# A change to a kernel

A Trainium2 kernel in raw Bass. Each change is traced through the code before it is run; then its result is given, and at the end why.

## The inputs

From the reference program:

~~~python
D_MODEL = 2048
BATCH = 1
SEQ = 256
DEPTH = 2
N_A_LAYERS = DEPTH // 2
N_B_LAYERS = DEPTH - N_A_LAYERS
SSM_WIDTH = D_MODEL // 2
SSM_GROUP = 16
SSM_GROUPS = SSM_WIDTH // SSM_GROUP
SSM_STATE = 64
DT_MIN = 0.001
DT_MAX = 0.1
N_HEADS = 16
HEAD_DIM = 128
N_KV_HEADS = 4
HEADS_PER_KV = N_HEADS // N_KV_HEADS
ATTN_WIDTH = N_HEADS * HEAD_DIM
KV_WIDTH = N_KV_HEADS * HEAD_DIM
N_BRANCH = 3
CMP_BLOCK = 32
CMP_STRIDE = 16
SEL_BLOCK = 64
N_SELECT = 16
WINDOW = 512
Q_BLOCK = 64
B_IN_WIDTH = ATTN_WIDTH * (1 + N_BRANCH) + N_BRANCH * N_HEADS
LN_EPS = 1e-5
DEEPNORM_ALPHA = (2 * DEPTH) ** 0.25
DEEPNORM_BETA = (8 * DEPTH) ** -0.25
MASK_VALUE = -1e30
FORCE_SCORE = 1e6
N_RET_HEADS = D_MODEL // (2 * HEAD_DIM)
N_NA_HEADS = D_MODEL // (2 * HEAD_DIM)
N_DIFF_HEADS = D_MODEL // (2 * HEAD_DIM)
N_X_HEADS = 4
X_HEAD_DIM = 128
N_MEM = 256
GRID_W = 64
NA_WIN_ROWS = 8
NA_WIN_COLS = 16
RET_CHUNK = 128
ATTN_BLOCK = 128
FFN_HIDDEN = -((-8 * D_MODEL) // (3 * 256)) * 256
def setup_inputs(seed=0):
    out = dict(first_inputs(seed))
    for name, value in second_inputs(seed + 1).items():
        if name != "x":
            out[name + "_2"] = value
    return out
def setup_inputs(seed=0):
    import zlib
    import numpy as np
    out = dict(_drawn_inputs(seed))
    spreads = {}
    factors = {'a_lam_re': 64.0,
     'a_lam_im': 48.056,
     'a_log_dt': 50.376,
     'a_b_re': 64.0,
     'a_b_im': 64.0,
     'a_c_re': 64.0,
     'a_c_im': 64.0,
     'a_b_glu': 8.0,
     'cmp_pos_k': 8.0,
     'cmp_pos_v': 8.0,
     'norm_xattn_g_2': 8.0,
     'norm_mem_g_2': 8.0,
     'norm_ffn_g_2': 2.766,
     'ret_out_g_2': 5.851,
     'na_q_g_2': 8.0,
     'na_k_g_2': 8.0,
     'na_rpb_2': 3.428,
     'diff_q_g_2': 7.781,
     'diff_k_g_2': 5.177,
     'lambda_k2_2': 3.317,
     'diff_out_g_2': 5.717,
     'xq_g_2': 8.0,
     'xk_g_2': 8.0}
    for name, (base, spread) in spreads.items():
        noise = np.random.default_rng([zlib.crc32(name.encode()), seed]).standard_normal(out[name].shape)
        drawn = base * np.exp(spread * noise) if base else spread * noise
        out[name] = jnp.asarray(drawn.astype(out[name].dtype))
    for name, factor in factors.items():
        out[name] = (out[name] * factor).astype(out[name].dtype)
    return out
~~~

## The kernel

This version passes the check below. Parts that the changes do not touch are left out, as marked.

~~~python
import math
from itertools import chain as join
from contextlib import ExitStack
import numpy as np
import concourse.bass as bass
from concourse import mybir
F32 = mybir.dt.float32
F32R = mybir.dt.float32r
ALU = mybir.AluOpType
ACT = mybir.ActivationFunctionType
AX_X = mybir.AxisListType.X
P = 128
D = 2048
T = 256
MT = T // P
FT = D // P
# ... lines 17 to 20 left out
COLS = 512
# ... lines 22 to 24 left out
NH = 16
DH = 128
KVH = 4
# ... lines 28 to 36 left out
XH = 4
# ... lines 38 to 40 left out
DEPTH = 2
# ... lines 42 to 52 left out
def alternate(steps, blocks=None, counts=()):
    for k, _ in enumerate(steps):
        for _ in range(counts[k] if k < len(counts) else 0):
            next(blocks)
# ... lines 57 to 61 left out
        self.eng, self.sem, self.n = eng, sem, 0
    def add(self, ins):
        ins.then_inc(self.sem, 1)
        self.n += 1
    def settle(self):
        self.eng.wait_ge(self.sem, self.n)
class Dense:
    def __init__(self, plan, src, kt, cols, blocks, chunks, style, iters=1, hidden=False, joined=False):
        self.src, self.kt, self.cols, self.blocks, self.style = src, kt, cols, blocks, style
        self.iters, self.body, self.hidden = iters, chunks // iters, hidden
# ... lines 72 to 79 left out
    def pair(self, c):
        return (self.chunk0 + c) % 2
# ... lines 82 to 87 left out
    def pair_uses(self, i, c):
        return i * (self.body // 2) + (self.chunk0 + c) // 2
class Loose:
    def __init__(self, plan, blocks):
        self.block0, self.blocks = plan["blocks"], blocks
        plan["blocks"] += blocks
def program(nc, a, out):
    ctx = ExitStack()
    with ctx:
        def sb(name, *shape, dt=F32):
            return ctx.enter_context(nc.sbuf_tensor(name, list(shape), dt))
        def ps(name, *shape):
            return ctx.enter_context(nc.psum_tensor(name, list(shape), F32))
        def sem(name):
            return ctx.enter_context(nc.semaphore(name))
        ring = sb("ring", P, SLOTS, SLOT)
        xtok = sb("xtok", P, MT, D)
# ... lines 105 to 107 left out
        actH, actL = act2[:, :, 0, :], act2[:, :, 1, :]
# ... lines 109 to 127 left out
        ident = sb("ident", P, P)
# ... lines 129 to 140 left out
        col_mask = sb("col_mask", P, GRID)
# ... lines 142 to 148 stand in the diff
        gates = sb("gates", P, MT, NGATE)
# ... lines 150 to 155 left out
        row_factor = spare[:, 0:T]
        rpb_pad = sb("rpb_pad", H8 * RPB_R, P)
        mark = sb("mark", P, 1)
        stats = sb("stats", P, MT, 24)
        moments = sb("moments", P, MT, 2)
        mean_sq = sb("mean_sq", P, MT)
        root = sb("root", P, MT)
        rstd = sb("rstd", P, MT)
# ... lines 164 to 171 left out
        psB = ps("psB", P, 512)
        psC = ps("psC", P, 512)
        turn_banks = [psA[:, 0, :], psA[:, 1, :], psB[:, :], psC[:, :]]
        def area(at, *shape):
            n = int(np.prod(shape))
            v = arena[:, at:at + n]
            if len(shape) == 2:
                return v.rearrange("p (a b) -> p a b", a=shape[0])
            if len(shape) == 3:
# ... lines 181 to 187 stand in the diff
        s5_work = [[area(6144 + 2048 * k + 512 * c, 2, T) for c in range(4)] for k in range(2)]
        b_raw, bbar_t = area(6144, 2, 512), area(7168, 512)
        turned_bc = [area(10240, 4, P), spare[:, :].rearrange("p (a b) -> p a b", a=4)]
# ... lines 191 to 197 stand in the diff
        kwT = area(3584, KVH, T)
        v_slc = area(4608, MT, 512)
# ... lines 200 to 204 left out
        rqT, rkT, rgT = (area(2048 * k, H8, T) for k in range(3))
# ... lines 206 to 214 left out
        A_RE, A_IM, A_DT, A_D, A_BGLU = 0, 32, 64, 96, 104
# ... lines 216 to 221 stand in the diff
        left_out, silu_done = sem("left_halves_out"), sem("hidden_silu_done")
# ... lines 223 to 225 left out
        ldt_landed, b_landed, ln_landed = sem("ldt_landed"), sem("b_landed"), sem("ln_landed")
# ... lines 227 to 230 left out
        cols_turned, cols_copied = sem("cols_turned"), sem("cols_copied")
        stats_ready = sem("row_statistics_ready")
# ... lines 233 to 240 stand in the diff
        act_h, act_l = sem("activation_highs_made"), sem("activation_lows_made")
# ... lines 242 to 277 left out
        def feat(w, first, tiles, iters=1, joined=True):
# ... lines 279 to 283 left out
        def tok(w, first, chunks, blocks, iters=1, k0=0, hidden=False):
# ... lines 285 to 294 left out
        kv_cmp = [feat(a["kv_w"], 4 * k, KVH) for k in range(2)]
# ... lines 296 to 306 left out
        ab_rq, ab_rk = feat(w_ab, 0, 8, 2), feat(w_ab, 8, 8, 2)
        ab_rv = tok(w_ab, 4, 2, 4)
        ab_nq, ab_nk, ab_nv = feat(w_ab, 32, 8, 2), feat(w_ab, 40, 8, 2), tok(w_ab, 12, 2, 4)
        ab_rg = feat(w_ab, 24, 8, 2, joined=False)
        ab_out = tok(a["w_out_ab_2"][0], 0, 4, 4, 2)
        layers = []
# ... lines 313 to 326 left out
        c_q, c_k = feat(a["w_in_c_2"][0], 0, NH, 4), feat(a["w_in_c_2"][0], NH, NH, 4)
        c_v = tok(a["w_in_c_2"][0], 8, 4, 4, 2)
        c_out = tok(a["w_out_c_2"][0], 0, 4, 4, 2)
        layers.append(tail(1))
        def attn(q, k, K, v, mode, bias=None, gate=None, first=True, last=True, halves=1, **more):
# ... lines 332 to 356 left out
        na = [attn(nqT[:, h, :], nkT[:, h, :], T, lambda t, o, h=h: nv[:, t, h * DH:(h + 1) * DH], "bias",
                   table[:, h, :].rearrange("p (q k) -> p q k", q=MT), fin="copy", to=nqT[:, h, :], q_head=h)
              for h in range(H8)]
# ... lines 360 to 379 left out
        norm_mem = [u for l in range(DEPTH) for u in pairs(mem_kT[:, l], XH, C_XK + l)]
# ... lines 381 to 390 left out
        for part in (norm_mem, norm_ret, norm_na, norm_x[0], norm_c, norm_do, norm_x[1]):
            for u in part:
                u["n"], u["s"] = n, spreads
                n += 1
# ... lines 395 to 409 stand in the diff
        def turn_bank(n):
            return mem_banks[n % 2] if n // 8 in TURN_MEM else turn_banks[n % IN_FLIGHT]
        def turn_room(n):
            return len(mem_banks) if n // 8 in TURN_MEM else IN_FLIGHT
        HALVES = 2 * SSM_TILES
        S5_FILL = [1] * 29 + [0, 1, 0]
# ... lines 416 to 422 stand in the diff
                return [(0, P, P), (1, T, T)]
            return [(m, m * T, u["K"]) for m in range(MT)]
        def await_chunks(eng, ph):
            for last in (ph.end - 2, ph.end - 1):
                eng.wait_ge(drained[last % 2], last // 2 + 1)
        def await_chunk(eng, ph, c):
            eng.wait_ge(drained[ph.pair(c)], (ph.chunk0 + c) // 2 + 1)
        def await_turn(eng, call):
            eng.wait_ge(turned_l, FT * (call + 1))
# ... lines 432 to 449 left out
        SPLITS = [(src, n, *into(H, L, first, n)) for src, n, H, L, first in (
# ... lines 451 to 456 left out
        rows = [
# ... lines 458 to 471 left out
            (rowsA[C_LAM + 2:C_LAM + 3, :], a["lambda_q2_2"]),
            (rowsA[C_LAM + 3:C_LAM + 4, :], a["lambda_k2_2"]),
# ... lines 474 to 479 stand in the diff
            (decay[:, 0, 8:16], a["ret_decay_bwd_2"].partition_broadcast(P).rearrange("p o h -> p (o h)")),
# ... lines 481 to 547 left out
        def _(pool):
# ... lines 549 to 625 left out
            def phase(q):
# ... lines 627 to 638 left out
                pool.tensor_tensor(cos, cos, sin, ALU.subtract).then_inc(phase_ready, 1)
# ... lines 640 to 645 left out
            for q in range(2, HALVES):
# ... lines 647 to 659 stand in the diff
                                   a[name][l:l + 1, :].partition_broadcast(P).rearrange("p o d -> p (o d)"))\
                        .then_inc(ln_landed, 16)
# ... lines 662 to 666 left out
# ... lines 667 to 673 stand in the diff
# ... lines 674 to 681 left out
# ... lines 682 to 688 stand in the diff
                for h in range(H8):
                    src = bass.AP(tensor=rpb_dram.tensor,
# ... lines 691 to 702 left out
        def _(pe):
            def turn(call, src, rms=None):
                for _ in turn_steps(call, src, rms):
                    pass
# ... lines 707 to 724 left out
            def turn_chunk(call, ph, i, c):
                j = i * ph.body + c
                pe.wait_ge(drained[ph.pair(c)], ph.pair_uses(i, c) + 1)
                for k in (2 * j, 2 * j + 1):
                    n = 8 * call + k
                    pe.wait_ge(turned_l, 2 * (n - turn_room(n) + 1))
                    bank = turn_bank(n)
                    for f in range(2):
                        for m in range(MT):
# ... lines 734 to 739 stand in the diff
                    .then_inc(row_spread, 1)
            def one_block(ph, i, c, b, turn_call=None, splits=(), hidden_before=None, late=None):
                xH, xL = inputs_at.get(id(ph), (actH, actL))
                if b == 0 and ph.chunk0 + c >= 2:
                    pe.wait_ge(drained[ph.pair(c)], ph.pair_uses(i, c))
                pair = acc[:, 2 * ph.pair(c):2 * ph.pair(c) + 2, :]
# ... lines 746 to 748 left out
                if ph.style == "tok":
# ... lines 750 to 754 left out
                    for t in range(ph.kt):
                        k = b * ph.kt + t
                        for m in range(MT):
                            rows = slice(m * P, (m + 1) * P)
                            for n, (x, w) in enumerate(((xH, high), (xH, low), (xL, high))):
                                ins = pe.matmul(pair[:, m, :], x[:, k, rows], w[:, t, :],
                                                start=k == 0 and n == 0, stop=k == last_k and n == 2)
# ... lines 762 to 769 stand in the diff
# ... lines 770 to 772 left out
                else:
                    for f in range(ph.cols // P):
                        dst = pair[:, 0, (b + f) * T:(b + f + 1) * T]
                        for t in range(ph.kt):
                            if turn_call is not None and i == 0 and c == 0 and b == 0:
                                pe.wait_ge(turned_l, FT * turn_call + t + 1)
# ... lines 779 to 783 left out
            def dense(ph, turn_call=None, splits=(), hidden_before=None):
                for i in range(ph.iters):
                    for c in range(ph.body):
                        for b in range(ph.blocks):
                            one_block(ph, i, c, b, turn_call, splits, hidden_before)
# ... lines 789 to 797 left out
            def block_steps(ph, turn_call=None, late=None):
                for i in range(ph.iters):
                    for c in range(ph.body):
                        for b in range(ph.blocks):
# ... lines 802 to 809 stand in the diff
                for _ in blocks:
                    pass
            def head_means(part):
# ... lines 813 to 890 left out
            pe.wait_ge(consts_landed, 16 * N_CONST)
            pe.wait_ge(s5_dt, 1)
# ... lines 893 to 899 stand in the diff
# ... lines 900 to 947 left out
            pe.wait_ge(cols_copied, 3)
# ... lines 949 to 954 left out
            next(items)
# ... lines 956 to 964 stand in the diff
            for s, (ph, src) in enumerate(zip(cmp_w1, (kcT, vcT))):
                for b in range(ph.blocks):
                    n = ph.block0 + b
                    pe.wait_ge(landed[n % SLOTS], 16 * (n // SLOTS + 1))
                    for j in range(16):
                        at = 16 * b + j
# ... lines 971 to 996 left out
            await_chunks(pe, b_q[0])
# ... lines 998 to 1005 stand in the diff
            def retention():
                for t in range(H8 + 1):
# ... lines 1008 to 1013 stand in the diff
# ... lines 1014 to 1038 left out
            await_chunks(pe, ab_nv)
            alternate(attend(na), block_steps(ab_rg), [1] * 8)
# ... lines 1041 to 1054 stand in the diff
                    if l == 0 and k == len(parts) - 1:
                        dense_turned(ffn_out, TURN_MIX[1], hidden_before=hidden_before)
# ... lines 1057 to 1063 stand in the diff
            alternate(attend(dif), blocks, [1] * 12)
# ... lines 1065 to 1068 left out
        def _(act):
            chain = Chain(act, act_step)
            def root_of_mean_square(call, eps):
                act.wait_ge(ms_ready, call + 1)
                act.activation(root[:, :], mean_sq[:, :], ACT.Sqrt, bias=consts[:, eps:eps + 1])\
                    .then_inc(root_ready, 1)
            def rms_rows(call, src):
                root_of_mean_square(call, 0)
                act.wait_ge(rstd_ready, call + 1)
                for k in range(2):
                    cols = slice(k * D // 2, (k + 1) * D // 2)
                    act.activation(hs[:, 1, cols], src[:, 1, cols], ACT.Identity, scale=rstd[:, 1:2])\
                        .then_inc(scaled[1], 1)
            def turn_out(call, gain=None):
                for _ in turn_steps(call, gain):
                    pass
            def turn_steps(call, gain=None):
                for n in range(8 * call, 8 * call + 8):
                    act.wait_ge(turned, n + 1)
                    for f in range(2):
                        bank = turn_bank(n)[:, f * T:(f + 1) * T]
                        k = 2 * (n - 8 * call) + f
                        scale = 1.0 if gain is None else colsB[:, gain + k:gain + k + 1]
# ... lines 1092 to 1097 stand in the diff
                    if ready is not None:
# ... lines 1099 to 1101 left out
            def split_weights(slot, split_slot, number, landings, first):
# ... lines 1103 to 1105 left out
                for k in range(2):
                    cols = slice(k * HALF, (k + 1) * HALF)
                    act.copy(wH[:, split_slot, cols], ring[:, slot, cols]).then_inc(h_made, 1)
# ... lines 1109 to 1119 left out
            def dense(ph, fn=None):
                for i in range(ph.iters):
                    for c in range(ph.body):
                        for b in range(ph.blocks):
                            one_block(ph, i, c, b, fn)
            def block_steps(ph, fn=None):
                for i in range(ph.iters):
                    for c in range(ph.body):
                        for b in range(ph.blocks):
                            one_block(ph, i, c, b, fn)
                            yield
# ... lines 1131 to 1137 left out
            def row_factors(rms):
                act.wait_ge(row_spread, DEFERRED.index(rms) + 1)
                act.copy(row_factor, psA[:, 0, 0:T]).then_inc(row_kept, 1)
            def turned_blocks(ph, dst, steps, rms):
                blocks = block_steps(ph, dst)
                next(blocks)
                next(steps)
                root_of_mean_square(rms, 0)
                next(blocks)
                row_factors(rms)
                for _ in blocks:
                    pass
# ... lines 1150 to 1175 left out
            def attend(part):
                for t in range(len(part) + 3):
# ... lines 1178 to 1186 left out
                    if 0 <= t - 1 < len(part):
# ... lines 1188 to 1194 left out
                        act.copy(probT[0:w, n % 2, 0:size], psB[0:w, 0:size]).then_inc(probT_ready, 1)
# ... lines 1196 to 1198 left out
            def small_numbers():
# ... lines 1200 to 1206 stand in the diff
                act.wait_ge(lg_abs, 1)
                chain.add(act.activation(decay[:, 2, :], decay[:, 2, :], ACT.Exp, scale=-1.0))
                chain.settle()
                act.activation(decay[:, 2, :], decay[:, 2, :], ACT.Ln, bias=consts[:, 3:4]).then_inc(lg_ln, 1)
# ... lines 1211 to 1274 left out
            def glu_gate(i, c, src):
                for f in range(2):
                    ft = 2 * c + f
                    ins = act.activation(glT[:, ft, :], src[:, f, :], ACT.Sigmoid,
                                         bias=colsA[:, A_BGLU + ft:A_BGLU + ft + 1])
# ... lines 1280 to 1284 left out
            await_chunks(act, kv_mem[1][1])
# ... lines 1286 to 1292 stand in the diff
            split_at(W1_BLOCKS.stop)
            for s in range(2):
                act.wait_ge(cmp_bias_ready, s + 1)
                act.activation(cmp_hid[:, s, :], psA[:, s, 0:KVH * NCMP], ACT.Gelu_apprx_tanh,
                               bias=cmp_bias[:, s:s + 1]).then_inc(cmp_hid_ready, 1)
            act.wait_ge(gate_w_landed, 16)
            act.copy(gateH[:, :, :], gate_w).then_inc(gate_h, 1)
# ... lines 1300 to 1321 left out
            act.wait_ge(branch_summed, 2 * NH)
# ... lines 1323 to 1336 stand in the diff
            for _ in range(8):
                next(blocks)
            act.wait_ge(ro_copied, H8)
# ... lines 1340 to 1347 stand in the diff
            split(S_NA)
            turns = turn_steps(TURN_XA[0], G_X)
            dense_turned(ab_out, turns)
            def tail_act(l, turns):
                xq, xo, parts = layers[l]
                turned_blocks(xq, xqT, turns, RMS_XA[l])
                await_chunks(act, xq)
# ... lines 1355 to 1410 left out
        def _(dve):
# ... lines 1412 to 1415 left out
            def mean_of_squares(centred):
                for m in range(MT):
                    chain.add(dve.bn_aggr(moments[:, m, :], stats[:, m, :]))
                chain.settle()
                mean, var = moments[:, :, 0:1].rearrange("p m o -> p (m o)"), \
                    moments[:, :, 1:2].rearrange("p m o -> p (m o)")
                if centred:
                    dve.tensor_copy(mean_sq[:, :], var).then_inc(ms_ready, 1)
                else:
                    chain.add(dve.tensor_tensor(mean_sq[:, :], mean, mean, ALU.mult))
                    chain.settle()
                    dve.tensor_tensor(mean_sq[:, :], mean_sq[:, :], var, ALU.add).then_inc(ms_ready, 1)
# ... lines 1428 to 1439 left out
            def row_diagonal(call):
                row_scale(call)
                dve.scalar_tensor_tensor(
                    out=probT[:, 0, 0:T].rearrange("p (m t) -> p m t", m=MT),
                    in0=ident[:, :].unsqueeze(1).to_broadcast([P, MT, P]), scalar=float(P),
                    in1=rstd[:, :].unsqueeze(2).to_broadcast([P, MT, P]), op0=ALU.mult, op1=ALU.mult)\
                    .then_inc(row_diag, 1)
# ... lines 1447 to 1450 left out
            def mean_squares(call, src, centred):
                if call in STATS_IN_DRAIN:
                    dve.wait_ge(stats_ready, (D // COLS) * (STATS_IN_DRAIN.index(call) + 1))
# ... lines 1454 to 1458 left out
                row_scale(call)
# ... lines 1460 to 1493 stand in the diff
                        scale = 1.0 if gain is None else colsB[:, gain + k:gain + k + 1]
                        dve.scalar_tensor_tensor(out=actL[:, k, :], in0=bank, scalar=scale,
                                                 in1=actH[:, k, :].bitcast(F32), op0=ALU.mult,
                                                 op1=ALU.subtract).then_inc(turned_l, 1)
# ... lines 1498 to 1531 left out
            def dense(ph, fn=None, then=None):
                for i in range(ph.iters):
                    for c in range(ph.body):
                        for b in range(ph.blocks):
                            one_block(ph, i, c, b, fn, then)
            def block_steps(ph, fn=None, rms=None):
                for i in range(ph.iters):
                    for c in range(ph.body):
                        for b in range(ph.blocks):
                            one_block(ph, i, c, b, fn, rms=rms if i == c == 0 and b == 1 else None)
                            yield
            def turned_blocks(ph, dst, steps, rms, last_stats):
                blocks = block_steps(ph, dst, rms)
                next(blocks)
                next(steps)
                for _ in last_stats:
                    pass
                row_means(rms)
                for _ in blocks:
                    pass
# ... lines 1552 to 1630 left out
                            ins = dve.scalar_tensor_tensor(out=s, in0=src, scalar=SCALE, in1=u["bias"],
                                                           op0=ALU.mult, op1=ALU.add)
# ... lines 1633 to 1650 left out
                            ins = dve.tensor_copy(u["to"], psC[:, :].rearrange("p (o t) -> p o t", o=2))
                        else:
                            ins = dve.tensor_copy(u["to"], psC[:, 0:T])
                        ins.then_inc(o_used, 1)
            def residual(ph, factor_, statistics=True, turns=None):
                def add(i, c, src):
                    x = xtok[:, :, bass.ts(i * ph.body + c, ph.cols)]
                    if ph.hidden:
                        for m in range(MT):
                            ins = dve.scalar_tensor_tensor(out=x[:, m, :], in0=src[:, m, :], scalar=rstd[:, m:m + 1],
                                                           in1=x[:, m, :], op0=ALU.mult, op1=ALU.add)
                        return ins
                    if factor_ == 1.0:
                        return dve.tensor_tensor(x, x, src, ALU.add)
                    return dve.scalar_tensor_tensor(out=x, in0=x, scalar=factor_, in1=src, op0=ALU.mult,
                                                    op1=ALU.add)
# ... lines 1667 to 1710 left out
            def keep(ph, dst):
                dense(ph, copy_to(ph, dst))
            def keep_steps(ph, dst):
                return block_steps(ph, copy_to(ph, dst))
# ... lines 1715 to 1717 left out
            dve.wait_ge(consts_landed, 16 * N_CONST)
            dve.tensor_copy(rowsA[64:96, :].rearrange("j (h p) -> j h p", h=2),
                            ldt2[64:96, :].unsqueeze(2).to_broadcast([32, 2, STATES])).then_inc(s5_dt, 1)
# ... lines 1721 to 1726 left out
            def V(k):
# ... lines 1728 to 1733 stand in the diff
# ... lines 1734 to 1872 left out
# ... lines 1873 to 1885 stand in the diff
            for s, ph in enumerate(cmp_w1):
# ... lines 1887 to 1890 left out
            dve.tensor_tensor(gateL[:, :, :], gate_w, gateH[:, :, :].bitcast(F32), ALU.subtract).then_inc(gate_l, 1)
# ... lines 1892 to 1908 left out
            alternate(attend(nsa_units), join(*(
                [block_steps(ph) for ph in b_z[0]] + [keep_steps(b_q[1], qT)] +
                [block_steps(ph) for ph in b_z[1]])), nsa_counts)
# ... lines 1912 to 1921 stand in the diff
                    chain.add(dve.tensor_scalar(d, later[:, :, :].rearrange("p m t -> p (m t)"),
                                                decay[:, 3, h:h + 1], None, ALU.mult))
                    chain.settle()
                    dve.scalar_tensor_tensor(out=d, in0=earlier[:, :, :].rearrange("p m t -> p (m t)"),
# ... lines 1926 to 1933 stand in the diff
# ... lines 1934 to 1956 left out
# ... lines 1957 to 1964 stand in the diff
# ... lines 1965 to 1968 left out
            def tail_dve(l, turns, last_stats):
                xq, xo, parts = layers[l]
                turned_blocks(xq, xqT, turns, RMS_XA[l], last_stats)
                await_chunks(dve, xq)
# ... lines 1973 to 2035 left out
# ... lines 2036 to 2042 stand in the diff
# ... lines 2043 to 2060 left out
~~~

## The check

Each version is built for the chip and then run in the instruction-level simulator with its race detector on. The run must end, and the outputs must be finite and agree with the reference within bounds. A version can fail by a data race, a semaphore race, a deadlock, NaN or inf, wrong values, a read of memory that it has not written, or a refusal by the build. The simulator fills memory that was never written with NaN and refuses most reads of bytes that still belong to an earlier tile.

## Change 1, to the kernel above

~~~diff
--- before.py
+++ after.py
@@ -142,7 +142,7 @@
         ldt2 = sb("ldt2", 96, 2)
         colsA = sb("colsA", P, P)
         colsB = sb("colsB", P, P)
-        colsC = sb("colsC", P, 64)
+        colsC = sb("colsC", P, P)
         consts = sb("consts", P, 5)
         decay = sb("decay", P, 4, 16)
         lam = sb("lam", P, 8)
@@ -181,7 +181,7 @@
                 return v.rearrange("p (a b c) -> p a b c", a=shape[0], b=shape[1])
             return v
         hs = area(10752, MT, D)
-        rowsA, rowsB, rowsC = area(8192, P), area(8320, P), area(8448, P)[0:64, :]
+        rowsA, rowsB, rowsC = area(8192, P), area(8320, P), area(8448, P)
         uT, zT5, glT = (area(2048 * k, 8, T) for k in range(3))
         gT = uT
         s5_sin, s5_cos = ([area(4096 + 1024 * k + 512 * c, 2, T) for k in range(2)] for c in range(2))
@@ -191,7 +191,8 @@
         wide_bc = mem_v[:, 1].rearrange("p m d -> p (m d)")[:, 0:512].rearrange("p (a b) -> p a b", a=4)
         bbar = score
         c_raw = probT
-        ln_rows = area(0, 2, D)
+        ln_rows = area(10752, 2, D)
+        ln_out = area(4608, 4, 2, T)
         kcT = area(0, KVH + 1, T)
         vcT = area(1280, KVH + 1, T)
         ksT = area(2560, KVH, T)
@@ -216,6 +217,7 @@
         (C_RET, C_NAQ, C_NAK, C_DQ, C_DK, C_DO, C_XQ, C_XK, C_LAM) = (
             112, 113, 114, 115, 116, 117, 119, 121, 123)
         G_MIX, G_X, G_MEM, G_FFN = 0, 32, 64, 96
+        C_LNG, C_LNB = 64, 96
         landed = [sem(f"weights_landed_{s}") for s in range(SLOTS)]
         blocks_done = sem("weight_blocks_done")
         drained = [sem(f"chunks_drained_{p}") for p in range(2)]
@@ -233,8 +235,8 @@
         row_diag, row_spread, row_kept = sem("row_diagonal_ready"), sem("row_factor_spread"), sem("row_factor_kept")
         ms_ready, root_ready, rstd_ready = sem("mean_square_ready"), sem("root_ready"), sem("rstd_ready")
         scaled = [sem(f"rows_scaled_{m}") for m in range(MT)]
-        ln_centred = sem("last_tile_centred")
-        ln_done = sem("layer_norm_done")
+        ln_centred, ln_filled, ln_high = sem("pieces_centred"), sem("layer_norm_tiles_filled"), sem("layer_norm_highs")
+        rq_scaled, rg_gated = sem("ret_queries_scaled"), sem("ret_gates_silu_done")
         turned = sem("tiles_turned")
         turned_h, turned_l = sem("turned_tiles_high"), sem("turned_tiles_low")
         h_made, l_made = sem("weight_highs_made"), sem("weight_lows_made")
@@ -395,15 +397,16 @@
                 spreads += not u["rows"]
         TURN_X, TURN_MEM, TURN_LN1, TURN_MIX, TURN_XA, TURN_FFN = 0, (1, 2), 3, (4, 7), (5, 8), (6, 9)
         RMS_MEM, LN1, LN2, RMS_MIX, RMS_XA, RMS_FFN = 0, 1, 2, (3, 6), (4, 7), (5, 8)
-        SCALED = {RMS_MEM: 1, RMS_MIX[0]: 2}
-        DEFERRED = [RMS_XA[0], RMS_FFN[0], RMS_MIX[1], RMS_XA[1], RMS_FFN[1]]
+        SCALED = {RMS_MEM: 1}
+        DEFERRED = [RMS_MIX[0], RMS_XA[0], RMS_FFN[0], RMS_MIX[1], RMS_XA[1], RMS_FFN[1]]
         LATE_TILE = FT // 2
         scaled_later = {id(ph) for l in range(DEPTH) for ph in
-                        (layers[l][0], *(x for pair in layers[l][2] for x in pair))} | {id(c_q), id(c_k), id(c_v)}
+                        (layers[l][0], *(x for pair in layers[l][2] for x in pair))} | {id(ph) for ph in (ab_rk, ab_rv, ab_nq, ab_nk, ab_nv, ab_rg, c_q, c_k, c_v)}
         inputs_at = {id(s5_glu): (geluH, geluL), id(ab_out): (hidH, outL), id(c_out): (hidL, outL)}
         for _, xo_, parts_ in layers:
             inputs_at[id(xo_)] = (xoH, xoL)
             inputs_at.update({id(ffn_out_): (hidH, hidL) for _, ffn_out_ in parts_})
+        TURN_LN = [TURN_LN1, TURN_MIX[0]]
         STATS_IN_DRAIN = [LN1, LN2, RMS_XA[0], RMS_FFN[0], RMS_MIX[1], RMS_XA[1], RMS_FFN[1]]
         IN_FLIGHT = len(turn_banks)
         mem_banks = [acc[:, 1, :], acc[:, 3, :]]
@@ -416,7 +419,6 @@
         MEM_FILL = [2, 2, 1, 1, 1, 1]
         def s5_pair(q):
             return q // 2, 2 * (q % 2)
-        LN_POOL = 3 * D // 4
         W1_BLOCKS = range(cmp_w1[0].block0, cmp_w1[1].block0 + cmp_w1[1].blocks)
         def spans(u):
             if "causal" in u:
@@ -474,6 +476,8 @@
             (rowsA[C_LAM + 4:C_LAM + 5, :], a["lambda_k2_2"]),
             (rowsC[0:BLOCK, :], a["cmp_pos_k"]),
             (rowsC[BLOCK:2 * BLOCK, :], a["cmp_pos_v"]),
+            (rowsC[C_LNG:C_LNG + 32, :], a["ln_g"].rearrange("l (j p) -> (l j) p", p=P)),
+            (rowsC[C_LNB:C_LNB + 32, :], a["ln_b"].rearrange("l (j p) -> (l j) p", p=P)),
             (w2[:, 0, :], a["cmp_w2_k"]),
             (w2[:, 1, :], a["cmp_w2_v"]),
             (decay[:, 0, 0:8], a["ret_decay_fwd_2"].partition_broadcast(P).rearrange("p o h -> p (o h)")),
@@ -647,13 +651,6 @@
                 phase(q)
                 if q % 2 == 1 and q < HALVES - 1:
                     widen((q + 1) // 2)
-            def layer_norm(l):
-                pool.wait_ge(ln_centred, l + 1)
-                pool.wait_ge(ln_landed, 32 * (l + 1))
-                x = xtok[:, MT - 1, 0:LN_POOL]
-                chain.add(pool.tensor_tensor(x, x, ln_rows[:, 0, 0:LN_POOL], ALU.mult))
-                chain.settle()
-                pool.tensor_tensor(x, x, ln_rows[:, 1, 0:LN_POOL], ALU.add).then_inc(ln_done, 1)
             def load_ln(l):
                 for k, name in enumerate(("ln_g", "ln_b")):
                     pool.dma_start(ln_rows[:, k, :],
@@ -667,7 +664,6 @@
             load_ln(0)
             pool.dma_start(gate_w, a["b_w_in"][0, :, NH * DH * (1 + BRANCHES):].rearrange(
                 "(t p) n -> p t n", p=P)).then_inc(gate_w_landed, 16)
-            layer_norm(0)
             for hh in range(2):
                 for r in range(1, BRANCHES):
                     for u in nsa[hh][r]:
@@ -682,7 +678,6 @@
             pool.tensor_scalar(later[:, :, :], later[:, :, :], 0.0, None, ALU.max).then_inc(lags_made, 1)
             pool.wait_ge(act_l, split_steps(S_NSA + 1))
             load_ln(1)
-            layer_norm(1)
             pool.wait_ge(pad_stored, 16)
             pool.wait_ge(ro_copied, H8)
             for r in range(ROWS):
@@ -734,6 +729,29 @@
                             ins = pe.transpose(bank[:, (f * MT + m) * P:(f * MT + m + 1) * P],
                                                xtok[:, m, (2 * k + f) * P:(2 * k + f + 1) * P], ident[:, :])
                     ins.then_inc(turned, 1)
+            def turn_piece(call, k):
+                n = 8 * call + k
+                if k % 2 == 0:
+                    pe.wait_ge(ln_centred, 8 * TURN_LN.index(call) + k + 2)
+                pe.wait_ge(turned_l, 2 * (n - turn_room(n) + 1))
+                bank = turn_bank(n)
+                for f in range(2):
+                    for m in range(MT):
+                        ins = pe.transpose(bank[:, (f * MT + m) * P:(f * MT + m + 1) * P],
+                                           xtok[:, m, (2 * k + f) * P:(2 * k + f + 1) * P], ident[:, :])
+                ins.then_inc(turned, 1)
+            def open_norm(call):
+                for k in range(IN_FLIGHT):
+                    turn_piece(call, k)
+                def late(t):
+                    if t % 2 == 0 and 0 < t <= FT // 2:
+                        turn_piece(call, IN_FLIGHT - 1 + t // 2)
+                return late
+            def late_chunk(call, ph):
+                def late(t):
+                    if t == LATE_TILE:
+                        turn_chunk(call, ph, ph.iters - 1, ph.body - 1)
+                return late
             def spread_rows(rms):
                 pe.wait_ge(row_diag, DEFERRED.index(rms) + 1)
                 pe.matmul(psA[:, 0, 0:T], mean_of[:, :], probT[:, 0, 0:T], start=True, stop=True)\
@@ -762,8 +780,8 @@
                 elif ph.joined:
                     bank = pair[:, b, :]
                     for t in range(ph.kt):
-                        if late is not None and t == LATE_TILE:
-                            turn_chunk(turn_call, late, late.iters - 1, late.body - 1)
+                        if late is not None:
+                            late(t)
                         if turn_call is not None and i == 0 and c == 0 and b == 0:
                             pe.wait_ge(turned_l, FT * turn_call + t + 1)
                         pe.matmul(bank.rearrange("p (h t) -> p h t", h=2), high[:, t, :], act2[:, t, :, :],
@@ -802,8 +820,8 @@
                             one_block(ph, i, c, b, turn_call if i == 0 else None,
                                       late=late if i == c == b == 0 else None)
                             yield
-            def turned_blocks(ph, call, rms, out_, after):
-                blocks = block_steps(ph, call, out_)
+            def turned_blocks(ph, call, rms, late, after):
+                blocks = block_steps(ph, call, late)
                 for _ in range(after):
                     next(blocks)
                 spread_rows(rms)
@@ -893,7 +911,7 @@
             await_turn(pe, TURN_X)
             pe.transpose(psA[:, 0, 0:P], rowsA[:, :], ident[:, :])
             pe.transpose(psA[:, 1, 0:P], rowsB[:, :], ident[:, :])
-            pe.transpose(psB[:, 0:64], rowsC[:, :], ident[0:64, 0:64]).then_inc(cols_turned, 1)
+            pe.transpose(psB[:, 0:P], rowsC[:, :], ident[:, :]).then_inc(cols_turned, 1)
             next(blocks)
             pe.wait_ge(lam_prod, 1)
             pe.wait_ge(masks_made, 1)
@@ -956,9 +974,8 @@
             pe.wait_ge(act_l, split_steps(S_GELU + 1))
             dense(s5_glu)
             dense(s5_out, splits=[S_GLU])
-            pe.wait_ge(ln_done, 2)
-            turn(TURN_LN1, xtok)
-            alternate(head_means(norm_mem), join(block_steps(kv_cmp[0], TURN_LN1), block_steps(kv_cmp[1])),
+            late = open_norm(TURN_LN1)
+            alternate(head_means(norm_mem), join(block_steps(kv_cmp[0], TURN_LN1, late), block_steps(kv_cmp[1])),
                       MEM_FILL)
             await_chunks(pe, kv_cmp[1])
             pe.wait_ge(pos_ready, 4)
@@ -998,8 +1015,8 @@
             alternate(attend(nsa_units), join(*(block_steps(ph) for ph in (*b_z[0], b_q[1], *b_z[1]))),
                       nsa_counts)
             dense(b_out, splits=[S_NSA])
-            turn(TURN_MIX[0], hs, RMS_MIX[0])
-            dense(ab_rq, TURN_MIX[0])
+            late = open_norm(TURN_MIX[0])
+            turned_blocks(ab_rq, TURN_MIX[0], RMS_MIX[0], late, 8)
             dense(ab_rk)
             dense(ab_rv)
             await_chunks(pe, ab_rv)
@@ -1008,6 +1025,8 @@
                     if t < H8:
                         if t >= 2:
                             pe.wait_ge(rs_decayed, t - 1)
+                        if t == 0:
+                            pe.wait_ge(rq_scaled, 2)
                         for m in range(MT):
                             ins = pe.matmul(psA[:, t % 2, m * T:(m + 1) * T], rkT[:, t, m * P:(m + 1) * P],
                                             rqT[:, t, :], start=True, stop=True)
@@ -1041,14 +1060,14 @@
             dense_turned(ab_out, TURN_XA[0], splits=[S_RET, S_NA])
             def tail_pe(l):
                 xq, xo, parts = layers[l]
-                turned_blocks(xq, TURN_XA[l], RMS_XA[l], (ab_out, c_out)[l], 2)
+                turned_blocks(xq, TURN_XA[l], RMS_XA[l], late_chunk(TURN_XA[l], (ab_out, c_out)[l]), 2)
                 alternate(head_means(norm_x[l]))
                 alternate(attend(xat[l]))
                 pe.wait_ge(act_l, split_steps(S_X[l] + 1))
                 dense_turned(xo, TURN_FFN[l])
                 for k, (ffn_in, ffn_out) in enumerate(parts):
                     if k == 0:
-                        turned_blocks(ffn_in, TURN_FFN[l], RMS_FFN[l], xo, 3)
+                        turned_blocks(ffn_in, TURN_FFN[l], RMS_FFN[l], late_chunk(TURN_FFN[l], xo), 3)
                     else:
                         dense(ffn_in)
                     hidden_before = (l * FFN_T + sum(FFN_PARTS[:k])) // 2
@@ -1057,7 +1076,7 @@
                     else:
                         dense(ffn_out, hidden_before=hidden_before)
             tail_pe(0)
-            turned_blocks(c_q, TURN_MIX[1], RMS_MIX[1], layers[0][2][-1][1], 2)
+            turned_blocks(c_q, TURN_MIX[1], RMS_MIX[1], late_chunk(TURN_MIX[1], layers[0][2][-1][1]), 2)
             blocks = join(block_steps(c_k), block_steps(c_v))
             alternate(head_means(norm_c), blocks, [2] * 8 + [1] * 4)
             pe.wait_ge(normed, norm_c[-1]["s"] + 1)
@@ -1092,6 +1111,18 @@
                         act.activation(actH[:, k, :], bank, ACT.Identity, scale=scale).then_inc(turned_h, 1)
                     if n % 2 == 1:
                         yield
+            def norm_out(call, l):
+                for n in range(8 * call, 8 * call + 8):
+                    act.wait_ge(turned, n + 1)
+                    k = 2 * (n - 8 * call)
+                    for f in range(2):
+                        at = 16 * l + k + f
+                        act.activation(ln_out[:, n % 4, f, :], turn_bank(n)[:, f * T:(f + 1) * T], ACT.Identity,
+                                       bias=colsC[:, C_LNB + at:C_LNB + at + 1],
+                                       scale=colsC[:, C_LNG + at:C_LNG + at + 1]).then_inc(ln_filled, 1)
+                    if n % 2 == 0:
+                        act.wait_ge(ln_filled, 2 * (8 * l + n - 8 * call) + 2)
+                        act.copy(actH[:, k:k + 2, :], ln_out[:, n % 4, :, :]).then_inc(ln_high, 1)
             def split(which, ready=None):
                 src, n, high, _ = SPLITS[which]
                 for k in range(0, n, 4):
@@ -1200,7 +1231,7 @@
                 act.wait_ge(cols_turned, 1)
                 act.copy(colsA[:, :], psA[:, 0, 0:P]).then_inc(cols_copied, 1)
                 act.copy(colsB[:, :], psA[:, 1, 0:P]).then_inc(cols_copied, 1)
-                act.copy(colsC[:, :], psB[:, 0:64]).then_inc(cols_copied, 1)
+                act.copy(colsC[:, :], psB[:, 0:P]).then_inc(cols_copied, 1)
                 yield
                 act.wait_ge(lam_sum, 1)
                 act.activation(lam[:, 2:4], psC[:, 0:2], ACT.Exp, scale=float(P)).then_inc(lam_exp, 1)
@@ -1286,7 +1317,7 @@
             split(S_GLU, glu_mixed)
             dense(s5_out)
             root_of_mean_square(LN1, 1)
-            turn_out(TURN_LN1)
+            norm_out(TURN_LN1, 0)
             alternate(head_roots(norm_mem), join(*(block_steps(ph, dst) for ph, dst in zip(kv_cmp, (kcT, vcT)))),
                       MEM_FILL)
             act.copy(mark[:, :], consts[:, 0:1]).then_inc(h_made, 2 * len(W1_BLOCKS))
@@ -1323,14 +1354,15 @@
             split(S_NSA)
             dense(b_out)
             root_of_mean_square(LN2, 1)
-            rms_rows(RMS_MIX[0], xtok)
-            turn_out(TURN_MIX[0], G_MIX)
+            norm_out(TURN_MIX[0], 1)
             def decays():
                 for h in range(H8):
                     yield
                     act.wait_ge(decay_arg, h + 1)
                     act.activation(table[:, h, :], table[:, h, :], ACT.Exp).then_inc(decay_ready, 1)
             dense(ab_rq, rqT)
+            root_of_mean_square(RMS_MIX[0], 0)
+            row_factors(RMS_MIX[0])
             alternate(decays(), block_steps(ab_rk, rkT), [1] * 8)
             dense(ab_rv)
             blocks = join(block_steps(ab_nq, nqT), block_steps(ab_nk, nkT), block_steps(ab_nv))
@@ -1340,8 +1372,17 @@
             alternate(head_roots(norm_ret + norm_na), blocks, [1] * 12)
             for _ in range(4):
                 next(blocks)
-            alternate(attend(na), block_steps(ab_rg, lambda i, c, src: act.activation(
-                rgT[:, bass.ds(i * 4 + 2 * c, 2), :], src, ACT.Silu)), [1] * 8)
+            def gate_steps():
+                for n, _ in enumerate(block_steps(ab_rg)):
+                    if n == 4:
+                        silu_gates(0)
+                    yield
+            def silu_gates(i):
+                for c in range(2):
+                    act.wait_ge(drained[ab_rg.pair(c)], ab_rg.pair_uses(i, c) + 1)
+                act.activation(rgT[:, 4 * i:4 * i + 4, :], rgT[:, 4 * i:4 * i + 4, :], ACT.Silu).then_inc(rg_gated, 1)
+            alternate(attend(na), gate_steps(), [1] * 8)
+            silu_gates(1)
             act.wait_ge(gated, 1)
             act.wait_ge(o_used, na[-1]["group"] + 1)
             split(S_RET)
@@ -1460,34 +1501,44 @@
             def rms_rows(call, src):
                 mean_squares(call, src, False)
                 scale_rows(src)
-            def layer_norm(call, l):
+            def layer_norm(call, l, turn_call):
                 mean_squares(call, xtok, True)
+                for k in range(D // COLS):
+                    for m in range(MT):
+                        x = xtok[:, m, k * COLS:(k + 1) * COLS]
+                        dve.tensor_scalar(x, x, moments[:, m, 0:1], rstd[:, m:m + 1], ALU.subtract, ALU.mult)\
+                            .then_inc(ln_centred, 1)
+                for n in range(8 * turn_call, 8 * turn_call + 8):
+                    k = 2 * (n - 8 * turn_call)
+                    full, high = ln_out[:, n % 4, :, :], actH[:, k:k + 2, :]
+                    dve.wait_ge(ln_filled, 2 * (8 * l + n - 8 * turn_call) + 2)
+                    if n % 2 == 1:
+                        chain.add(dve.tensor_copy(high, full))
+                        chain.settle()
+                    else:
+                        dve.wait_ge(ln_high, 4 * l + k // 4 + 1)
+                    dve.tensor_tensor(actL[:, k:k + 2, :], full, high.bitcast(F32), ALU.subtract).then_inc(turned_l, 2)
+            def rest_of_norm(l, statistics=False):
                 dve.wait_ge(ln_landed, 32 * (l + 1))
-                g, b = ln_rows[:, 0, :], ln_rows[:, 1, :]
-                for m in reversed(range(MT)):
-                    ins = dve.tensor_scalar(xtok[:, m, :], xtok[:, m, :], moments[:, m, 0:1],
-                                            rstd[:, m:m + 1], ALU.subtract, ALU.mult)
-                    if m == MT - 1:
-                        ins.then_inc(ln_centred, 1)
-                    else:
-                        chain.add(ins)
-                chain.settle()
-                dve.wait_ge(ln_centred, l + 1)
-                for w, op in ((g, ALU.mult), (b, ALU.add)):
-                    for m, lo in ((0, 0), (MT - 1, LN_POOL)):
-                        x = xtok[:, m, lo:]
-                        ins = dve.tensor_tensor(x, x, w[:, lo:], op)
-                        if op == ALU.mult or m == 0:
-                            chain.add(ins)
-                    chain.settle()
-                ins.then_inc(ln_done, 1)
-                dve.wait_ge(ln_done, 2 * (l + 1))
+                for k in range(D // COLS):
+                    for m in range(MT):
+                        x = xtok[:, m, k * COLS:(k + 1) * COLS]
+                        for row, op in ((0, ALU.mult), (1, ALU.add)):
+                            chain.add(dve.tensor_tensor(x, x, ln_rows[:, row, k * COLS:(k + 1) * COLS], op))
+                            chain.settle()
+                        if statistics:
+                            chain.add(dve.bn_stats(stats[:, m, 6 * k:6 * k + 6], x))
+                        yield
+            def beside(blocks, rest):
+                for _ in blocks:
+                    next(rest, None)
+                    yield
             def turn_out(call, gain=None):
                 for _ in turn_steps(call, gain):
                     pass
             def turn_steps(call, gain=None):
                 for n in range(8 * call, 8 * call + 8):
-                    dve.wait_ge(turned_h, 2 * n + 2)
+                    dve.wait_ge(turned_h, 2 * n + 2 - 16 * sum(call > at for at in TURN_LN))
                     for f in range(2):
                         bank = turn_bank(n)[:, f * T:(f + 1) * T]
                         k = 2 * (n - 8 * call) + f
@@ -1728,6 +1779,9 @@
                 return ssm[:, k, :]
             def small_numbers():
                 dve.wait_ge(cols_copied, 3)
+                for at in (C_LNG + 16, C_LNB + 16):
+                    chain.add(dve.tensor_tensor(colsC[:, at:at + 16], colsC[:, at:at + 16],
+                                                colsB[:, G_MIX:G_MIX + 16], ALU.mult))
                 for k_gain, q_gain, n in ((C_NAK, C_NAQ, 1), (C_DK, C_DQ, 1), (C_XK, C_XQ, 2)):
                     chain.add(dve.scalar_tensor_tensor(
                         out=colsA[:, k_gain:k_gain + n], in0=colsA[:, k_gain:k_gain + n], scalar=SCALE,
@@ -1873,13 +1927,15 @@
             dve.wait_ge(glu_mixed, 2)
             split(S_GLU)
             residual(s5_out, ALPHA)
-            layer_norm(LN1, 0)
-            turn_out(TURN_LN1)
+            layer_norm(LN1, 0, TURN_LN1)
+            rest = rest_of_norm(0)
             for s, x in enumerate((kcT, vcT)):
                 dve.memset(x[:, KVH, BLOCK:T], 0.0).then_inc(pos_ready, 1)
                 dve.tensor_copy(x[:, KVH, 0:BLOCK], colsC[:, BLOCK * s:BLOCK * (s + 1)]).then_inc(pos_ready, 1)
-            alternate(head_norm(norm_mem), join(*(keep_steps(ph, dst) for ph, dst in zip(kv_cmp, (kcT, vcT)))),
-                      MEM_FILL)
+            alternate(head_norm(norm_mem), beside(
+                join(*(keep_steps(ph, dst) for ph, dst in zip(kv_cmp, (kcT, vcT)))), rest), MEM_FILL)
+            for _ in rest:
+                pass
             dve.wait_ge(h_made, 2 * W1_BLOCKS.stop)
             dve.engine_nop().then_inc(l_made, 2 * len(W1_BLOCKS))
             split_weights(W1_BLOCKS.stop % SLOTS, W1_BLOCKS.stop % SPLIT_SLOTS, W1_BLOCKS.stop)
@@ -1912,10 +1968,15 @@
             dve.wait_ge(branch_summed, 2 * NH)
             split(S_NSA)
             residual(b_out, ALPHA)
-            layer_norm(LN2, 1)
-            rms_rows(RMS_MIX[0], xtok)
-            turn_out(TURN_MIX[0], G_MIX)
-            keep(ab_rq, rqT)
+            layer_norm(LN2, 1, TURN_MIX[0])
+            rest = rest_of_norm(1, True)
+            for _ in beside(keep_steps(ab_rq, rqT), rest):
+                pass
+            for _ in rest:
+                pass
+            chain.settle()
+            mean_of_squares(False)
+            row_diagonal(RMS_MIX[0])
             def decays():
                 for h in range(H8):
                     d = table[:, h, :]
@@ -1926,8 +1987,17 @@
                                              scalar=decay[:, 3, 8 + h:9 + h], in1=d, op0=ALU.mult,
                                              op1=ALU.add).then_inc(decay_arg, 1)
                     yield
+            def scale_queries():
+                await_chunks(dve, ab_rq)
+                dve.wait_ge(row_kept, DEFERRED.index(RMS_MIX[0]) + 1)
+                for k in range(2):
+                    q = rqT[:, 4 * k:4 * k + 4, :]
+                    dve.tensor_tensor(q, q, row_factor.unsqueeze(1).to_broadcast([P, 4, T]), ALU.mult)\
+                        .then_inc(rq_scaled, 1)
+                    yield
             dve.wait_ge(lags_made, 1)
-            alternate(decays(), keep_steps(ab_rk, rkT), [1] * 8)
+            rest = scale_queries()
+            alternate(decays(), beside(keep_steps(ab_rk, rkT), rest), [1] * 8)
             keep(ab_rv, rv)
             def retention():
                 for t in range(H8 + 1):
@@ -1957,8 +2027,11 @@
             alternate(head_norm(norm_ret + norm_na), blocks, [1] * 12)
             alternate(mask_biases(), blocks, [1] * 4)
             dve.wait_ge(bias_masked, H8)
-            alternate(attend(na), block_steps(ab_rg), [1] * 8)
-            await_chunks(dve, ab_rg)
+            def by_rows_factor(i, c, src):
+                return dve.tensor_tensor(rgT[:, 4 * i + 2 * c:4 * i + 2 * c + 2, :], src,
+                                         row_factor.unsqueeze(1).to_broadcast([P, 2, T]), ALU.mult)
+            alternate(attend(na), block_steps(ab_rg, by_rows_factor), [1] * 8)
+            dve.wait_ge(rg_gated, 2)
             dve.tensor_tensor(rgT, rgT, rqT, ALU.mult).then_inc(gated, 1)
             dve.wait_ge(gated, 1)
             dve.wait_ge(o_used, na[-1]["group"] + 1)
@@ -2036,7 +2109,7 @@
             turns = turn_steps(TURN_XA[1], G_X + 16)
             last_stats = residual(c_out, 1.0, turns=turns)
             tail_dve(1, turns, last_stats)
-N_CONST = 27
+N_CONST = 29
 _IN = ['x', 'a_w_in', 'a_lam_re', 'a_lam_im', 'a_log_dt', 'a_b_re', 'a_b_im', 'a_c_re', 'a_c_im', 'a_d',
        'a_w_glu', 'a_b_glu', 'a_w_out', 'kv_w', 'cmp_pos_k', 'cmp_w1_k', 'cmp_w2_k', 'cmp_pos_v', 'cmp_w1_v',
        'cmp_w2_v', 'b_w_in', 'b_w_out', 'ln_g', 'ln_b', 'mem_2', 'norm_mix_g_2', 'norm_xattn_g_2',
~~~

### Trace

1. The hunks in order:
 - `colsC` grows from 64 to 128 columns and `rowsC` to 128 rows.
 - `ln_rows` moves from arena word 0 to 10752, onto `hs`. `ln_out` is new at 4608..6656.
 - `C_LNG, C_LNB = 64, 96` are added.
 - `ln_done` goes; `ln_filled`, `ln_high`, `rq_scaled`, `rg_gated` come.
 - `SCALED`, `DEFERRED`, `scaled_later` and `TURN_LN` change.
 - Two row DMAs are added, and `N_CONST` goes from 27 to 29.
 - Pool's `layer_norm` goes.
 - PE gains `turn_piece`, `open_norm`, `late_chunk`, the new `late` call and a wait on `rq_scaled`.
 - ACT gains `norm_out`, the wider `colsC` copy and `silu_gates`.
 - DVE gains a piecewise `layer_norm`, `rest_of_norm`, `beside`, `scale_queries`, `by_rows_factor`, the gain fold and a shifted `turned_h` wait.

2. Constants. `ln_g` rearranged `l (j p) -> (l j) p` gives 2·16 = 32 rows, at 64..95; `ln_b` takes 96..127. With 2·BLOCK = 64 rows of `cmp_pos`, all 128 rows of `rowsC` are written before the transpose, which runs after `consts_landed` reaches 16·29. Two new entries match 29 − 27. The transpose uses the full `ident` and writes 128 fp32 columns of psB, inside one bank. `colsC` adds 256 bytes per partition and there are three more semaphores; both are small.

3. Gain fold. `for at in (C_LNG + 16, C_LNB + 16)` multiplies only layer 1's columns by `G_MIX`, columns 0..15 of `colsB`. `norm_out` reads `C_LNG + 16*l + k + f`, so l = 1 reads 80..95 and 112..127. The tiles turned for call 4 therefore hold gain·LN, lacking only the row factor. `ln_rows` still holds the plain gains for `xtok`. The DVE write comes long before the `ms_ready` that ACT awaits before `norm_out`.

4. Centring. Eight increments, two per 512 columns. `turn_piece` k = 0 waits 2, k = 2 waits 4, k = 6 waits 8; each piece spans 256 columns, so k = 0 and 1 share chunk 0. For call 4, `TURN_LN.index` adds 8. These counts fit.

5. Turn banks and `ln_out` slots. Piece n waits `turned_l` ≥ 2(n − 3), meaning piece n − 4 is finished. `k=4` thus waits for piece 0. ACT fills `ln_out[:, n % 4]` only after `turned` ≥ n + 1, so DVE has already read that slot. DVE waits `ln_filled` 2(8l + j) + 2: j = 0 gives 2, j = 7 gives 16, and l = 1 starts at 18. For even j, `ln_high` is awaited at 4l + j/2 + 1: 1, 2, 3, 4, then 5..8. For odd j, DVE writes the high half itself and settles. `turned_l` rises by 2 per piece, 16 per call, as PE's `FT * turn_call + t + 1` expects.

6. Late pieces. t = 2, 4, 6, 8 issue pieces 4, 5, 6, 7. At t = 2 the matmul needs piece 1, already issued; at t = 8 it needs piece 4, issued at t = 2. Within the block no piece is needed before it is issued.

7. Does `head_means(norm_mem)` hold PE before those late pieces? `alternate` takes one step of `head_means` before `next(blocks)`, with only pieces 0..3 issued. DVE reaches `head_norm(norm_mem)`, and ACT `head_roots(norm_mem)`, only after all eight pieces. If the first PE step waited on either, piece 4 would never be issued and the cycle would close. The bodies of these generators are left out, so the printed lines neither show nor exclude that wait. This stays the main open risk. At `TURN_MIX[0]` the blocks of `ab_rq` follow `open_norm` directly, so the question does not arise there.

8. The weights of the first block: ACT and DVE must have split them before `norm_out` ends. The explicit priming `split_at(W1_BLOCKS.stop)` suggests that splitting runs ahead, but the body is left out.

9. `turned_h` no longer rises in calls 3 and 4. The wait is now 2n + 2 − 16·`sum(call > at)`: nothing off for calls 0..2, 32 off from call 5 on. At n = 40 it is 50, and ACT has then raised 3·16 + 2 = 50. It agrees.

10. `xtok` in place. `rest_of_norm` rewrites what PE transposes. DVE passed `ln_filled` for piece 7, which follows `turned` and so every transpose. DVE's own centred values are covered too, since piece 6 waited on the full `ln_centred` count. The Trainium skill's page on VectorE says the DRAIN does not make a same-engine read-after-write safe; `chain.settle()` follows both the multiply and the add, and stands before `mean_of_squares(False)`.

11. `ln_rows` reload. `load_ln(1)` waits for `act_l` of S_NSA, which DVE passes only after draining `rest`. The first load's guard is left out. `hs` is no longer written by RMS_MIX[0]. `SCALED` drops that entry, matching the removed `rms_rows` on both engines.

12. `ln_out` against its overlaps: `glT` and `v_slc` lie there. Layer 0 fills it after `s5_out`. `v_slc` cannot be written until later blocks, which follow the last `turned_l`. For layer 1, `rgT` is written far later.

13. Row factor. `DEFERRED` gains RMS_MIX[0] at the front, so the counts shift together. `ab_rq` has 8 blocks, and `after=8` consumes exactly those. DVE finishes `keep_steps(ab_rq)`, then raises `ms_ready` to 4. ACT answers after its own `ab_rq`, DVE makes the diagonal, PE spreads it and ACT keeps it. No engine waits on a later one. psA bank 0 was freed by `turned_l`, awaited at t = 15. Retention writes psA only after `rq_scaled` = 2, which follows `row_kept`.

14. `ab_rk` joins `scaled_later` and needs the factor. `beside` runs block 0, then `scale_queries` waits on `row_kept`, before block 1. The existing `rms` argument acts at `b == 1`, so the chunk's drain belongs there; the drain body is left out.

15. Gates. `by_rows_factor` writes two tiles at 4i + 2c, covering 0..7. `silu_gates(0)` runs at n = 4, when blocks 0..3 are already issued on every engine, and waits for both pairs' drains. `silu_gates(1)` comes after the last block. `rg_gated` = 2 precedes the product. The factor is overwritten only in the tail, after `gated`.

16. Weighing. Counts, slots and reuse all close on the printed lines. The riskiest new access is the refill of `ln_out[:, n % 4]`; it is closed by `pe.wait_ge(turned_l, 2 * (n - turn_room(n) + 1))`. The remaining risk is a deadlock at `head_means(norm_mem)`, whose first step is not printed. The forecast is a pass, with a hang as the alternative.

Verdict before the run: it passes the check (chance of passing: 62 in 100).

### Result

The version passed the check.

## Why change 1 passed

A near version failed with a semaphore race:

~~~text
SemaphoreRace: Activation (I-23199) increments semaphore 143:turned_tiles_high from 52 to 54 and is not ordered after DVE (I-27588)'s wait for it >= 52, which can be met by DVE (I-27587) (incremented it to 52) and also by this update: on hardware the wait may pass after either.
~~~

From that version to this one:

~~~diff
--- before.py
+++ after.py
@@ -236,5 +236,5 @@
         ms_ready, root_ready, rstd_ready = sem("mean_square_ready"), sem("root_ready"), sem("rstd_ready")
         scaled = [sem(f"rows_scaled_{m}") for m in range(MT)]
-        ln_centred, ln_filled = sem("pieces_centred"), sem("layer_norm_tiles_filled")
+        ln_centred, ln_filled, ln_high = sem("pieces_centred"), sem("layer_norm_tiles_filled"), sem("layer_norm_highs")
         rq_scaled, rg_gated = sem("ret_queries_scaled"), sem("ret_gates_silu_done")
         turned = sem("tiles_turned")
@@ -1123,5 +1123,5 @@
                     if n % 2 == 0:
                         act.wait_ge(ln_filled, 2 * (8 * l + n - 8 * call) + 2)
-                        act.copy(actH[:, k:k + 2, :], ln_out[:, n % 4, :, :]).then_inc(turned_h, 2)
+                        act.copy(actH[:, k:k + 2, :], ln_out[:, n % 4, :, :]).then_inc(ln_high, 1)
             def split(which, ready=None):
                 src, n, high, _ = SPLITS[which]
@@ -1514,6 +1514,8 @@
                     dve.wait_ge(ln_filled, 2 * (8 * l + n - 8 * turn_call) + 2)
                     if n % 2 == 1:
-                        dve.tensor_copy(high, full).then_inc(turned_h, 2)
-                    dve.wait_ge(turned_h, 2 * n + 2)
+                        chain.add(dve.tensor_copy(high, full))
+                        chain.settle()
+                    else:
+                        dve.wait_ge(ln_high, 4 * l + k // 4 + 1)
                     dve.tensor_tensor(actL[:, k:k + 2, :], full, high.bitcast(F32), ALU.subtract).then_inc(turned_l, 2)
             def rest_of_norm(l, statistics=False):
@@ -1537,5 +1539,5 @@
             def turn_steps(call, gain=None):
                 for n in range(8 * call, 8 * call + 8):
-                    dve.wait_ge(turned_h, 2 * n + 2)
+                    dve.wait_ge(turned_h, 2 * n + 2 - 16 * sum(call > at for at in TURN_LN))
                     for f in range(2):
                         bank = turn_bank(n)[:, f * T:(f + 1) * T]
~~~

The easiest break was the handshake for the high halves of the turned tiles. In the near version ACT (even `n`) and DVE (odd `n`) both raised `turned_h` by 2, and DVE waited `2 * n + 2` on it. At n = 24 ACT brings it to 50; at n = 25 DVE's `tensor_copy` brings it to 52 and DVE waits for 52. ACT's n = 26 needs `turned` ≥ 27 and its own `ln_filled`. PE's piece 26 asks only `ln_centred` ≥ 4, which DVE's centring raises before this loop, and `turned_l` ≥ 46, while 48 was reached by call 2. So ACT may add its 2 first, and the wait could pass before DVE's copy had landed. The message names this: Activation "from 52 to 54", not ordered after DVE's "wait for it >= 52".

Here `ln_high` is raised by ACT alone and awaited at `4 * l + k // 4 + 1`. DVE's own copy is covered by `chain.add(dve.tensor_copy(high, full))` and `chain.settle()`, and `turned_h` is left untouched in these two calls. The term `- 16 * sum(call > at for at in TURN_LN)` keeps later waits exact. The deciding rule is that an increment which a wait does not count, but which can meet it in place of a counted one, must be ordered after the wait or after the increments that the wait counts; the message reports a breach of it.

On a chip. No chip run of this version is shown, and a pass in the simulator leaves that open.

The trace in hindsight. The forecast was right. Step 5, with step 9, decided it: `ln_high` 1 to 4 then 5 to 8, DVE's own copy settled, and 82 − 32 = 50 = 3·16 + 2 at n = 40; all recount. Neither step asked whether two engines raise one counter, which was the near version's fault, and step 16 ranked the `ln_out` refill as riskiest instead. Step 16 overstates when it says that reuse closes on the printed lines, since parts of steps 11 and 12 do not; The pass settles, for the simulator, the doubts of step 7 (a cycle through `head_means(norm_mem)`) and step 8. Steps 7, 8, the first load in 11, the `v_slc` order in 12, the eight blocks in 13 and the drain in 14 rested on left-out lines.

To carry over. When a change splits a producer's work between two engines, check whether both raise the counter a consumer awaits. If one engine can run ahead and meet the wait in the other's place, give each producer its own semaphore and rebase later waits.
